# A change to a kernel

A Trainium2 kernel in Tile. Each change is traced through the code before it is run; then its result is given, and at the end why.

## The inputs

From the reference program:

~~~python
D_MODEL = 1024
BATCH = 1
SEQ = 512
DEPTH = 2
PLE_DIM = 256
GRID_W = 64
EPS = 1e-6
ROPE_THETA = 10000.0
HA = 4
DH_A = 64
DV_A = 2 * DH_A
WIDTH_A = HA * DV_A
QBLK = 128
CB = 512
CONV_W = 31
HC = 8
DC = 64
WIDTH_C = HC * DC
NA_KR = 8
NA_KC = 16
D_FF = int(math.ceil(8 * D_MODEL / 3 / 256) * 256)
COLS = [
    HA * 2 * DH_A,
    HA * 2 * DH_A,
    WIDTH_A,
    2 * CB,
    WIDTH_C,
    WIDTH_C,
    WIDTH_C,
    3 * D_MODEL,
]
SPLITS = list(np.cumsum(COLS)[:-1].tolist())
D_IN = int(sum(COLS))
kernel_name = "hybrid_diffattn_conformer_natten_block"
_drawn_inputs = setup_inputs
def setup_inputs(seed: int = 0) -> dict:
    key = jax.random.key(seed)
    ks = iter(jax.random.split(key, 32))
    L, D = DEPTH, D_MODEL
    def nrm(shape, scale):
        return jax.random.normal(next(ks), shape, jnp.float32) * scale
    def gain(shape):
        return 1.0 + nrm(shape, 0.02)
    return {
        "x": nrm((BATCH, SEQ, D), 1.0),
        "p": nrm((DEPTH, BATCH, SEQ, PLE_DIM), 1.0),
        "norm_mix": gain((L, D)),
        "w_in": nrm((L, D, D_IN), D ** -0.5),
        "lam_q1": nrm((L, DH_A), 0.1),
        "lam_k1": nrm((L, DH_A), 0.1),
        "lam_q2": nrm((L, DH_A), 0.1),
        "lam_k2": nrm((L, DH_A), 0.1),
        "subln_g": gain((L, DV_A)),
        "conv_w": nrm((L, CONV_W, 1, CB), CONV_W ** -0.5),
        "conv_b": nrm((L, CB), 0.02),
        "cln_g": gain((L, CB)),
        "cln_b": nrm((L, CB), 0.02),
        "rpb": nrm((L, HC, 2 * NA_KR - 1, 2 * NA_KC - 1), 0.02),
        "w_br_a": nrm((L, WIDTH_A, D), WIDTH_A ** -0.5),
        "w_br_b": nrm((L, CB, D), CB ** -0.5),
        "w_br_c": nrm((L, WIDTH_C, D), WIDTH_C ** -0.5),
        "w_o": nrm((L, D, D), D ** -0.5),
        "norm_ffn": gain((L, D)),
        "w_ffn_gate": nrm((L, D, D_FF), D ** -0.5),
        "w_ffn_up": nrm((L, D, D_FF), D ** -0.5),
        "w_ffn_down": nrm((L, D_FF, D), D_FF ** -0.5),
        "norm_ple": gain((L, D)),
        "w_ple_in": nrm((L, PLE_DIM, D), PLE_DIM ** -0.5),
        "w_ple_gate": nrm((L, D, D), D ** -0.5),
        "norm_final": gain((D,)),
    }
def setup_inputs(seed=0):
    import zlib
    import numpy as np
    out = dict(_drawn_inputs(seed))
    spreads = {}
    factors = {'norm_mix': 2.743,
     'subln_g': 5.781,
     'conv_b': 3.297,
     'cln_g': 5.805,
     'cln_b': 6.187,
     'rpb': 8.0,
     'norm_ffn': 3.454,
     'norm_ple': 8.0,
     'norm_final': 2.804}
    for name, (base, spread) in spreads.items():
        noise = np.random.default_rng([zlib.crc32(name.encode()), seed]).standard_normal(out[name].shape)
        drawn = base * np.exp(spread * noise) if base else spread * noise
        out[name] = __import__('jax').numpy.asarray(drawn.astype(out[name].dtype))
    for name, factor in factors.items():
        out[name] = (out[name] * factor).astype(out[name].dtype)
    return out
~~~

## The kernel

This version passes the check below. Parts that the changes do not touch are left out, as marked.

~~~python
import math
import numpy as np
import concourse.bass as bass
import concourse.bacc as bacc
import concourse.tile as tile
from concourse import mybir
from concourse.bass_utils import run_bass_kernel_spmd
from concourse.masks import make_identity
F32 = mybir.dt.float32
F32R = mybir.dt.float32r
I32 = mybir.dt.int32
AF = mybir.ActivationFunctionType
ALU = mybir.AluOpType
AX = mybir.AxisListType
PSUM = bass.MemoryType.PSUM
DRAM = bass.MemoryType.DRAM
P = 128
L = 2
S = 512
GW = 64
GR = 8
D = 1024
KD = 8
HA = 4
HC = 8
CB = 512
CON3W = 31
HALO = CON3W // 2
NA_KR = 8
NA_KC = 16
NW = 448
KEYS = ((0, 192), (64, 256), (192, 256), (320, 192))
PLE = 256
DFF = 2816
NFB = DFF // P
PARTS = (range(0, 8), range(8, 15), range(15, 22))
EPS = 1e-6
OFF_QA, OFF_KA, OFF_VA, OFF_GLU = 0, 512, 1024, 1536
OFF_QC, OFF_KC, OFF_VC, OFF_G = 2560, 3072, 3584, 4096
FILL = -1.0e30
PAR_L = 8 + 8 + 8 + 1 + 4 + 4 + 4 + 4 * CON3W
PAR = L * PAR_L + 8
WARM = 8
BG = dict(glu=2, natten=1, values=3, diff=1, gatec=2, branchc=2, gateb=4, mergea=4, mergea2=2)
FIRST = (["v"] * 4 + ["pt"] * 2 + ["y", "b"], ["y"] * 5 + ["pt"] * 2 + ["b"])
EARLY = 6
QUARTERS = (2, 4, 6)
ORDER = (0, 2, 4, 6, 1, 3, 5, 7)
GAP = 144
HIGH = 200
WAIT = 3
SOON = 20
VALW = 2
BACC = dict(dynamic_dma_scratch_size=1024)
def lam_init(i):
    return 0.8 - 0.6 * math.exp(-0.3 * i)
class Net:
# ... lines 58 to 64 left out
        self.live = []
# ... lines 66 to 71 left out
    def run(self, gen):
        e = [self.now, gen, self.phase]
        self.live.append(e)
        self.step(e)
        return e
    def step(self, e):
        ph, self.phase = self.phase, e[2]
        try:
            e[0] = self.now + next(e[1])
            e[2] = self.phase
        except StopIteration:
            self.live.remove(e)
        self.phase = ph
    def tick(self):
        self.now += 1
        for e in list(self.live):
            while e in self.live and e[0] <= self.now:
                self.step(e)
        if self.queue and max(self.free, self.queue[0][0]) <= self.now:
            _, gen, ph, gap = self.queue.pop(0)
            self.free = self.now + gap
            old, self.phase = self.phase, ph
            self.run(gen)
            self.phase = old
    def later(self, gen, delay, gap):
        self.queue.append((self.now + delay, gen, self.phase, gap))
    def drain(self, e):
        while e in self.live:
            self.step(e)
    def chunk(self):
        self.chunks += 1
        if self.chunks % 4 == 0:
            self.tick()
    def ready(self, fn):
        if self.rb is not None:
            fn()
        else:
            self.wait.append((self.phase, fn))
    def nm(self, s):
        self.uid += 1
        return f"{self.phase}_{s}_{self.uid}"
    def sb(self, tag, shape, dt=F32, bufs=None):
        return self.pool.tile(shape, dt, name=self.nm(tag), tag=tag, bufs=bufs or self.bufs[tag])
    def parts_of(self, tag, shape, n, dt=F32):
        t = self.sb(tag, [P, n, *shape], dt)
        return [t[:, k] for k in range(n)]
    def ps(self, tag, shape=(P, 512), dt=F32):
        return self.psum.tile(list(shape), dt, name=self.nm(tag), tag=tag, bufs=self.pbufs[tag])
    def act(self, out, in_, func, table=None, **kw):
        i = self.nc.scalar.activation(out, in_, func, **kw)
        if table is not None:
            if table != self.act_set:
                self.act_prev, self.act_now, self.act_set = self.act_now, [], table
            for q in self.act_prev:
                self.tc.add_manual_dep(
                    i.ins, q,
                    mybir.DependencyInfo(mybir.DependencyClass.NoSync, mybir.DependencyReason.DATA),
                    reason="table",
                )
            self.act_now.append(i.ins.name)
        return i
    def tt(self, out, a, b, op):
        return self.nc.vector.tensor_tensor(out, a, b, op)
    def stt(self, out, a, s, b, op0, op1):
        return self.nc.vector.scalar_tensor_tensor(out, a, s, b, op0, op1)
    def split(self, hi, lo, src):
        self.act(hi, src, AF.Copy)
        return self.tt(lo, src, hi.bitcast(F32), ALU.subtract)
    def weights(self, ap, n):
        with self.tc.high_priority(offset=min(self.w_ahead, self.tc.cur_priority - self.p0)):
            raw = self.sb("wr", [P, 1024])
            hi = self.sb("wh", [P, 1024], F32R)
            lo = self.sb("wl", [P, 1024], F32R)
            self.nc.sync.dma_start(raw[:, :n], ap[:, :n])
            self.low = self.split(hi[:, :n], lo[:, :n], raw[:, :n])
        return hi, lo
    def mm3(self, out, wh, wl, ah, al, first, last):
        mm = self.nc.tensor.matmul
        mm(out, wh, ah, start=first, stop=False)
        mm(out, wh, al, start=False, stop=False)
        mm(out, wl, ah, start=False, stop=last)
    def gemm(self, out, ap, acts, first=True, last=True):
        n = len(acts)
        for o in range(0, n, 8):
            c = min(8, n - o)
            wh, wl = self.weights(ap[:, o * P:(o + c) * P], c * P)
            for k in range(c):
                s = slice(k * P, (k + 1) * P)
                h = self.halves(acts[o + k])
                self.mm3(out, wh[:, s], wl[:, s], h[0], h[1],
                         first and o + k == 0, last and o + k == n - 1)
                self.chunk()
    def pair(self, outs, aps, acts):
        n = len(acts)
        ws = [self.weights(ap, n * P) for ap in aps]
        for ks in (range(n - 1), (n - 1,)):
            for out, (wh, wl) in zip(outs, ws):
                for k in ks:
                    s = slice(k * P, (k + 1) * P)
                    self.mm3(out, wh[:, s], wl[:, s], *self.halves(acts[k]), k == 0, k == n - 1)
                    self.chunk()
    def norm(self, sq, n, waits, done, spread=True, eps=None):
        nc = self.nc
        yield waits[0]
        st = self.ps("tr", (P, 4, P))
        for c in range(4):
            nc.tensor.transpose(st[:, c, :], sq[:, c * P:(c + 1) * P], self.ident)
        with self.tc.high_priority(offset=min(200, self.tc.cur_priority - self.p0) if n == D and self.p0 is not None else 0):
            sm = self.sb("sm", [P, 4])
            nc.vector.tensor_reduce(out=sm, in_=st, op=ALU.add, axis=AX.X)
            ms = self.sb("sm", [P, 4])
            if eps is None:
                nc.vector.tensor_scalar(ms, sm, 1.0 / n, EPS, ALU.mult, ALU.add)
            else:
                self.stt(ms, sm, 1.0 / n, eps, ALU.mult, ALU.add)
            col = self.sb("rc", [P, 4])
            nc.gpsimd.tensor_tensor(col, ms, self.power, ALU.pow)
        yield waits[1]
        bc = self.ps("tr", (P, 4, P))
        for c in range(4):
            nc.tensor.transpose(bc[:, c, :], col[:, c:c + 1].to_broadcast([P, P]), self.ident)
        bc = bc.rearrange("p a b -> p (a b)")
        done(col, self.spread(bc) if spread else bc)
    def rows(self, col, rb):
        self.col, self.rb = col, rb
        wait, self.wait = self.wait, []
        for ph, fn in wait:
            old, self.phase = self.phase, ph
            fn()
            self.phase = old
        if self.xin:
            self.renorm = self.run(self.scaled(self.xin))
            self.xin = None
    def scaled(self, xs):
        for k, x in enumerate(xs):
            yield 1
            self.tt(x, x, self.rb, ALU.mult)
            self.hs.append(self.operand(x, self.par(self.i, "mix", k), "h"))
    def main_norm(self, sq, waits=(2, 2), x=None):
        self.col = self.rb = None
        self.xin, self.hs = x, []
        self.run(self.norm(sq, D, waits, self.rows))
    def spread(self, bc):
        r = self.sb("rb", [P, 512])
        self.act(r, bc, AF.Copy)
        return r
    def operand(self, x, g, h):
        if h == "b":
            h = self.sb(h, [P, 512], F32R), self.sb(h, [P, 512], F32R)
        elif isinstance(h, str):
            h = self.sb(h, [P, 2, 512], F32R)
        hi, lo = self.halves(h)
        self.act(hi, x, AF.Copy, scale=g)
        self.low_x = self.stt(lo, x, g, hi.bitcast(F32), ALU.mult, ALU.subtract)
        return h
    def halves(self, h):
        return h if isinstance(h, tuple) else (h[:, 0, :], h[:, 1, :])
    def norm_chunk(self, k, x, g, tag, st):
        if k == KD - 1:
            self.sumsq(k, x, st)
        h = self.operand(x, g, tag)
        if k < KD - 1:
            self.sumsq(k, x, st)
        return h
    def sumsq(self, k, x, st):
        if k == 0:
            st.append(self.sb("ss", [P, 512]))
            self.act(st[0], x, AF.Square)
        else:
            q = self.sb("t", [P, 512])
            self.act(q, x, AF.Square)
            self.tt(st[0], st[0], q, ALU.add)
    def build(self):
        nc, tc, a = self.nc, self.tc, self.a
        self.bufs = dict(wr=3, wh=3, wl=3, h=8, qk=2, kh=2, v=4, pt=2, y=5, z=5, x=4, t=7, rp=4,
                         e=4, a=3, r=2, rb=1, ss=1, sm=8, rc=4, b=2, s=8)
        self.bg, self.w_ahead = BG, 400
        self.pbufs = dict(mm=3, sc=2, tr=2, av=1)
        with tc.tile_pool(name="sb", bufs=1) as self.pool, \
                tc.tile_pool(name="ps", bufs=1, space=PSUM) as self.psum, \
                tc.tile_pool(name="dr", bufs=1, space=DRAM) as dram:
            xs = dram.tile([KD, P, 512], F32, name="xs")
            self.pis = dram.tile([KD, P, 512], F32, name="pis")
# ... lines 255 to 263 left out
        self.parts = self.sb("par", [P, PAR], bufs=1)
# ... lines 265 to 267 left out
        head = self.sb("a", [P, KD + P])
# ... lines 269 to 273 left out
        for _ in range(WARM):
# ... lines 275 to 280 left out
        self.first = [self.ps(tag) for tag in ("mm", "mm", "mm", "sc")]
        h, st = [], []
# ... lines 283 to 311 left out
    def opening_products(self, hi, lo, ah, al):
        mm = self.nc.tensor.matmul
        cols = [slice(m * P, m * P + P) for m in range(len(self.first))]
        for m, ps in enumerate(self.first):
            mm(ps, hi[:, cols[m]], ah, start=True, stop=False)
            if m == 0:
                mm(ps, lo[:, cols[m]], ah, start=False, stop=False)
        for m, ps in enumerate(self.first):
            mm(ps, hi[:, cols[m]], al, start=False, stop=False)
        for m, ps in enumerate(self.first[1:], 1):
            mm(ps, lo[:, cols[m]], ah, start=False, stop=False)
    def small(self):
        for tag in ("ident", "ones"):
            self.sb(tag, [P, P], bufs=1)
        for tag in ("onesr", "zeror"):
            self.sb(tag, [P, P], F32R, bufs=1)
        for tag, n in (("b", 512), ("s", 12), ("sm", 8), ("rc", 4)):
            self.sb(tag, [P, n])
        for tag, n in (("lam", 2 * L), ("nlam", L), ("subg", L), ("power", 4)):
            self.sb(tag, [P, n], bufs=1)
        self.sb("gap", [P, GAP], bufs=1)
    def par(self, i, name, k=0):
        off = {"mix": 0, "ffn": 8, "ple": 16, "sub": 24, "cb": 25, "lg": 29, "lb": 33, "cw": 37}
        c = L * PAR_L + k if name == "fin" else i * PAR_L + off[name] + k
        return self.parts[:, c:c + 1]
    def consts(self):
        nc, a = self.nc, self.a
# ... lines 339 to 367 left out
    def layer(self, i, h, xsrc, xs):
        self.i, self.h = i, h
        zs, cs = [], []
        self.todo = self.taps(zs, cs)
        self.glu(zs)
        if i == 0:
            self.lambdas()
        yc, ya, yb = [], [], []
        sn, sd = {}, {}
        self.natten_in(0, sn, yc)
        self.drain(self.renorm)
        self.h = self.hs
        self.natten_v(sn)
        last = self.glu_last(zs)
        self.natten_in(1, sn, yc)
        next(last)
        self.natten_in(2, sn, yc)
        next(last)
        self.natten_in(3, sn, yc)
        acc, gb = [], []
        self.diff_in(0, sd, ya)
        self.diff_v(0, sd)
        self.diff_in(1, sd, ya)
        self.gate_c(acc, 0)
        self.diff_in(2, sd, ya)
        self.diff_v(1, sd)
        self.diff_in(3, sd, ya)
        for m in range(1, KD):
            self.gate_c(acc, m)
        for m in range(2):
            self.gate_b(gb, m, AF.Copy, None)
        for g in acc + gb:
            self.act(g, g, AF.Sigmoid, table="sigmoid")
        self.branch_c(acc, yc)
        for m in range(2, 4):
            self.gate_b(gb, m, AF.Sigmoid, "sigmoid")
        self.merge_a(ya, acc)
        conv = self.run(self.conv(cs, yb))
        pairs = self.inputs()
        for m in range(4, KD):
            self.gate_b(gb, m, AF.Sigmoid, "sigmoid")
            for n in ((0, 1), (2,), (3,), ())[m - 4]:
                self.input_block(pairs, n)
        self.drain(conv)
        mg = self.merge_b(yb, acc, gb)
        ws = self.pair_weights(4)
        x, h = self.w_o(mg, xsrc)
# ... lines 415 to 417 left out
    def proj(self, col0, tag="mm"):
        if self.first:
            return self.first.pop(0)
        ps = self.ps(tag)
        self.gemm(ps, self.a["w_in"][self.i, col0 // P], self.h)
        return ps
    def glu(self, zs):
        self.phase = "glu"
        if not self.first:
            self.first = [self.ps("mm") for _ in range(2)]
            self.pair(self.first, [self.a["w_in"][self.i, (OFF_GLU + o) // P] for o in (CB, 0)], self.h)
        nc = self.nc
        for j in range(3):
            sg, ta = self.sb("t", [P, 512]), self.sb("t", [P, 512])
            z = self.sb("z", [P, GW + 2 * HALO, GR])
            zs.append(z)
            pg = self.proj(OFF_GLU + CB + j * P, "sc" if self.i == 0 and j == 2 else "mm")
            def gate(pg=pg, sg=sg):
                self.tt(sg, pg, self.rb, ALU.mult)
                self.act(sg, sg, AF.Sigmoid, table="sigmoid")
            self.ready(gate)
            pa = self.proj(OFF_GLU + j * P)
            def value(j=j, pa=pa, sg=sg, ta=ta, z=z):
                self.tt(ta, pa, self.rb, ALU.mult)
                zc = self.gated(z, ta, sg)
                if j:
                    self.background(zc, self.bg["glu"])
            self.ready(value)
    def gated(self, z, a, g):
        nc = self.nc
        zc = self.tt(z[:, HALO:HALO + GW, :].rearrange("p a b -> p (a b)"), a, g, ALU.mult)
        nc.vector.memset(z[:, 0:HALO, 0:1], 0.0)
        nc.vector.memset(z[:, HALO + GW:, GR - 1:GR], 0.0)
        nc.vector.tensor_copy(z[:, 0:HALO, 1:GR], z[:, GW:GW + HALO, 0:GR - 1])
        nc.vector.tensor_copy(z[:, HALO + GW:, 0:GR - 1], z[:, HALO:2 * HALO, 1:GR])
        return zc
    def glu_last(self, zs):
        self.phase = "glu"
        sg = self.sb("t", [P, 512])
        z = self.sb("z", [P, GW + 2 * HALO, GR])
        self.act(sg, self.proj(OFF_GLU + CB + 3 * P), AF.Sigmoid, table="sigmoid")
        yield
        self.phase = "glu"
        self.gated(z, self.proj(OFF_GLU + 3 * P), sg)
        zs.append(z)
        yield
    def taps(self, zs, cs):
        for j, z in enumerate(zs):
            zf = z.rearrange("p a b -> p (a b)")
            c = self.sb("z", [P, 512])
            cs.append(c)
            for d in range(CON3W):
                w = self.par(self.i, "cw", j * CON3W + d)
# ... lines 471 to 476 left out
    def background(self, after, n):
        ph, self.phase = self.phase, "conv"
        for _ in range(n):
            i = next(self.todo, None)
            if i is not None:
                self.tc.add_manual_dep(
                    i.ins, after.ins.name,
                    mybir.DependencyInfo(mybir.DependencyClass.NoSync, mybir.DependencyReason.DATA),
                    reason="background")
        self.phase = ph
    def conv(self, cs, ys):
        self.phase = "conv"
        nc, i = self.nc, self.i
        for _ in self.todo:
            pass
        sm = self.sb("ss", [P, 512])
        self.tt(sm, cs[0], cs[1], ALU.add)
        self.tt(sm, sm, cs[2], ALU.add)
        self.tt(sm, sm, cs[3], ALU.add)
        hi, lo = (self.sb("rp", [P, 512], F32R) for _ in range(2))
        self.split(hi, lo, sm)
        yield 2
        mu = self.ps("tr")
        nc.tensor.matmul(mu, self.ones_r, hi, start=True, stop=False)
        nc.tensor.matmul(mu, self.ones_r, lo, start=False, stop=True)
        st = []
        for j, c in enumerate(cs):
            self.stt(c, mu, -1.0 / CB, c, ALU.mult, ALU.add)
            self.sumsq(j, c, st)
        def done(col, rb):
            for j, c in enumerate(cs):
                self.tt(c, c, rb, ALU.mult)
                sg = self.sb("t", [P, 512])
                self.act(sg, c, AF.Sigmoid, table="sigmoid",
                         scale=self.par(i, "lg", j), bias=self.par(i, "lb", j))
                self.nc.vector.tensor_scalar(c, c, self.par(i, "lg", j), self.par(i, "lb", j),
                                             ALU.mult, ALU.add)
                if j % 2 == 0:
                    two = self.parts_of("qk", [2, 512], 2, F32R)
                y = two[j % 2]
                self.tt(c, c, sg, ALU.mult)
                self.split(y[:, 0, :], y[:, 1, :], c)
                ys.append(y)
        yield from self.norm(st[0], CB, (3, 1), done)
    def values(self, ap, parts):
        mm = self.nc.tensor.matmul
        accs = [self.ps("mm", (P, 2, 256)) for _ in range(2)]
        for o in range(0, KD, 4):
            wh, wl = self.weights(ap[:, o * 256:(o + 4) * 256], 1024)
            both = [(k, t) for k in range(o, o + 4) for t in range(4)]
            if o == 0:
                both.sort(key=lambda kt: kt[1] // 2)
            for n, (k, t) in enumerate(both):
                s = slice((k - o) * 256, (k - o + 1) * 256)
                out = accs[t // 2][:, t % 2, :]
                ts = slice(t * P, (t + 1) * P)
                mm(out, self.h[k][:, 0, ts], wh[:, s], start=k == 0 and t % 2 == 0,
                   stop=False, skip_group_check=True)
                mm(out, self.h[k][:, 0, ts], wl[:, s], start=False, stop=False,
                   skip_group_check=True)
                mm(out, self.h[k][:, 1, ts], wh[:, s], start=False,
                   stop=k == KD - 1 and t % 2 == 1, skip_group_check=True)
                if n % 2:
                    self.chunk()
        vs = []
        for acc in accs:
            v = self.sb("v", [P, 2, 512], F32R)
            for t in range(2):
                for hi, lo, a in parts(v[:, t], acc[:, t]):
                    self.split(hi, lo, a)
            vs.append(v)
        return vs
    def natten_in(self, pr, st, ys):
        self.phase = "natten"
        st4 = self.sb("qk", [P, 4, 512], F32R)
        k2 = self.sb("x", [P, 2, 512], F32R)
        for s, off in enumerate((OFF_QC, OFF_KC)):
            ps = self.proj(off + pr * P)
            f = 1.0 if s else 0.125
            nat, low = self.sb("kh", [P, 512], F32R), self.sb("t", [P, 512], F32R)
            if pr == 0:
                t = low.bitcast(F32)
                self.stt(t, ps, f, self.rb, ALU.mult, ALU.mult)
                ps, f = t, 1.0
            self.act(nat, ps, AF.Copy, scale=f)
            self.background(self.stt(low, ps, f, nat.bitcast(F32), ALU.mult, ALU.subtract),
                            self.bg["natten"])
            self.stack(nat, low, st4[:, 2 * s:2 * s + 2], k2 if s else None)
        ys.append(self.sb("y", [P, 2, 512], F32R))
        for u in range(2):
            self.later(self.natten_unit(pr, u, st4, k2, st, ys[pr]), 6 if pr == 3 else 5 if pr else 11, 2)
    def stack(self, nat, low, one, two):
        for n, part in enumerate((nat, low)):
            for st, r in ((one, 64 * n), (two, 64 - 64 * n)):
                for u in range(2):
                    if st is not None:
                        self.nc.sync.dma_start(st[r:r + 64, u].bitcast(F32),
                                               part[64 * u:64 * u + 64].bitcast(F32))
    def natten_v(self, st):
        self.phase = "natten"
        mm = self.nc.tensor.matmul
        accs = [self.ps(t) for t in ("mm", "mm", "av", "sc")]
        for o in range(0, KD, 2):
            wh, wl = self.weights(self.a["w_vc"][self.i][:, o * 512:(o + 2) * 512], 1024)
            self.background(self.low, self.bg["values"])
            for k in (o, o + 1):
                s = slice((k - o) * 512, (k - o + 1) * 512)
                for t, out in enumerate(accs):
                    hi, lo = (a[:, t * P:(t + 1) * P] for a in self.halves(self.h[k]))
                    mm(out, hi, wh[:, s], start=k == 0, stop=False)
                    mm(out, hi, wl[:, s], start=False, stop=False)
                    mm(out, lo, wh[:, s], start=False, stop=k == KD - 1)
                    self.chunk()
        vs = [self.sb("v", [P, 4, 4, 64], F32R) for _ in range(3)]
        ends = [self.sb("x", [P, 4, 4, 64], F32R) for _ in range(2)]
        for t in (0, 3, 1, 2):
            acc = accs[t]
            a = acc.rearrange("p (a u c) -> p a u c", u=2, c=64)
            for r in range(2):
                if t + r in (0, 4):
# ... lines 597 to 599 left out
                w = w[o:o + 64]
                self.split(w[:, :, 0::3], w[:, :, 1:3], a[64 * r:64 * r + 64])
        for r, w in enumerate(ends):
            self.nc.sync.dma_start(w[64 - 64 * r:P - 64 * r].bitcast(F32), w[64 * r:64 * r + 64].bitcast(F32))
        st["v"] = [w.rearrange("p a b c -> p (a b c)") for w in (*vs, *ends)]
    def natten_unit(self, pr, u, st4, k2, st, y):
        nc, i = self.nc, self.i
        mm = nc.tensor.matmul
        head = 2 * pr + u
# ... lines 609 to 616 left out
        for half, b in enumerate(bs):
# ... lines 618 to 637 left out
        for qt, e in enumerate(es):
            self.act(e, e, AF.Copy, scale=m[:, 8 + qt:9 + qt])
        yield WAIT
        at = lambda t: slice(t * P, (t + 1) * P)
# ... lines 642 to 648 left out
        with sooner():
            self.split(p12[:, 0], p12[:, 1], pt.rearrange("p a b -> p (a b)"))
        pt = self.ps("tr", (P, 4, P))
        turn(pt[:, 0], es[2][:, P:])
# ... lines 653 to 658 left out
        with sooner():
            self.split(p3[:, 0], p3[:, 1], pt[:, :256])
            self.split(pe[:64], pe[64:], pt[:64, 256:])
        yield VALW
        vs = [v[:, head * P:head * P + P] for v in st["v"]]
        av = self.ps(("av", "mm")[u])
        def values(c, v, p, first=False, last=False):
            mm(av[:, c], v, p, start=first, stop=last, skip_group_check=True)
        for k in range(2):
            values(slice(0, 256), vs[0], p12[:, k, :256], first=k == 0)
        for k in range(2):
            values(slice(256, 512), vs[2], p3[:, k])
        for k in range(2):
            values(slice(128, 384), vs[1], p12[:, k, 256:])
        values(at(0), vs[3], pe[:, :P])
        values(at(3), vs[4], pe[:, P:], last=True)
        rs, ro = (slice(0, 64), slice(64, P))[::-1 if u else 1]
        self.split(y[rs, 0], y[rs, 1], av[rs])
        self.tt(y[rs, 1], y[rs, 1].bitcast(F32), av[ro], ALU.add)
    def gate_c(self, acc, m):
        self.phase = "gatec"
        ps = self.proj(OFF_G + 2 * D + m * P)
        if m % 2 == 0:
            acc += self.parts_of("x", [512], 2)
        self.background(self.act(acc[m], ps, AF.Copy), self.bg["gatec"])
    def branch_c(self, acc, ys):
        self.phase = "branchc"
        for m in range(KD):
            ps = self.ps("mm")
            self.gemm(ps, self.a["w_br_c"][self.i, m], ys)
            self.background(self.tt(acc[m], acc[m], ps, ALU.mult), self.bg["branchc"])
    def merge_a(self, ys, acc):
        self.phase = "mergea"
        for m in range(KD):
            ps = self.proj(OFF_G + m * P)
            g = self.sb("t", [P, 512])
            self.background(self.act(g, ps, AF.Sigmoid, table="sigmoid"), self.bg["mergea"])
            pb = self.ps("mm")
            self.gemm(pb, self.a["w_br_a"][self.i, m], ys)
            self.tt(g, g, pb, ALU.mult)
            self.background(self.tt(acc[m], acc[m], g, ALU.add), self.bg["mergea2"])
    def gate_b(self, gs, m, func, table):
        self.phase = "gateb"
        ps = self.proj(OFF_G + D + m * P)
        if m % 2 == 0:
            gs += self.parts_of("v", [512], 2)
        self.background(self.act(gs[m], ps, func, table=table), self.bg["gateb"])
    def merge_b(self, ys, acc, gs):
        self.phase = "mergeb"
        out = []
        for m in range(KD):
            pb = self.ps("mm")
            self.gemm(pb, self.a["w_br_b"][self.i, m], ys)
            self.tt(gs[m], gs[m], pb, ALU.mult)
            self.tt(acc[m], acc[m], gs[m], ALU.add)
            mg = self.sb("y" if m < 5 else "v", [P, 2, 512], F32R)
            self.split(mg[:, 0, :], mg[:, 1, :], acc[m])
            out.append(mg)
        return out
    def scores(self, out, st4, k2, u, qs, ks):
        for n, st in enumerate((st4[:, 2 + u], k2[:, u])):
            self.nc.tensor.matmul(out, st4[:, u, qs], st[:, ks], start=n == 0, stop=n == 1)
    def diff_in(self, head, st, ys):
        self.phase = "diff"
        if head == 0:
            st["tabs"] = []
            for t in range(2):
                c = self.sb("r", [P, 512])
                self.nc.sync.dma_start(c, self.a["rope"][t])
                st["tabs"].append(c)
        st4 = self.sb("qk", [P, 4, 512], F32R)
        k2 = self.sb("x", [P, 2, 512], F32R)
        for s, off in enumerate((OFF_QA, OFF_KA)):
            ps = self.proj(off + head * P)
            raw, rot = self.sb("rp", [P, 512]), self.sb("rp", [P, 512])
            self.act(raw, ps, AF.Copy, scale=1.0 if s else 0.125)
            for b in range(4):
                o = b ^ 1
                self.nc.sync.dma_start(rot[32 * b:32 * b + 32], raw[32 * o:32 * o + 32])
            self.background(self.tt(raw, raw, st["tabs"][0], ALU.mult), self.bg["diff"])
            self.tt(rot, rot, st["tabs"][1], ALU.mult)
            self.tt(raw, raw, rot, ALU.add)
            nat, low = self.sb("kh", [P, 512], F32R), raw.bitcast(F32R)
            self.split(nat, low, raw)
            self.stack(nat, low, st4[:, 2 * s:2 * s + 2], k2 if s else None)
        box = dict(s0=self.sb("sm", [P, 4]))
        for qt in range(4):
            self.later(self.diff_unit(head, qt, st4, k2, st, box, ys), 6 if head else 7, 2)
    def diff_v(self, g, st):
        self.phase = "diff"
        st["v", g] = self.values(self.a["w_va"][self.i, g], lambda v, a: ((v[:, 0:256], v[:, 256:512], a),))
    def diff_unit(self, head, qt, st4, k2, st, box, ys):
        nc, i = self.nc, self.i
        half, t = qt // 2, qt % 2
        box[qt] = self.probs(st4, k2, qt, box["s0"])
        if t == 0:
            return
        yield 3
        ats = [box[2 * half], box[2 * half + 1]]
        pps = []
        for kp in range(2):
            pt = self.ps("tr", (P, 2, 256))
            for u in range(2):
                for t in range(2):
                    kc = 2 * kp + u
                    nc.tensor.transpose(pt[:, u, t * P:(t + 1) * P],
                                        ats[t][:, kc * P:(kc + 1) * P], self.ident)
            pp = self.sb("pt", [P, 2, 2, 256], F32R)
            self.split(pp[:, 0], pp[:, 1], pt)
            pps.append(pp)
        yield 2
        if half == 0:
            box["av"] = self.ps("av")
        av = box["av"]
        cs = slice((head % 2) * P, (head % 2) * P + P)
        for kp in range(2):
            for u in range(2):
                v = st["v", head // 2][kp][:, u].rearrange("p (a b) -> p a b", a=2)
                self.mm3(av[:, half * 256:half * 256 + 256], v[:, 0, cs], v[:, 1, cs],
                         pps[kp][:, 0, u], pps[kp][:, 1, u], kp * 2 + u == 0, kp * 2 + u == 3)
        if half == 0:
            return
        eps = self.sb("sm", [P, 4])
        self.stt(eps, box["s0"], EPS, box["s0"], ALU.mult, ALU.mult)
        o = self.sb("t", [P, 512])
        sq = self.sb("ss", [P, 512])
        self.act(sq, av, AF.Square)
        self.act(o, av, AF.Copy, scale=self.subg[:, i:i + 1])
        def done(col, bc):
            self.tt(o, o, bc, ALU.mult)
            y = self.sb("y", [P, 2, 512], F32R)
            self.split(y[:, 0, :], y[:, 1, :], o)
            ys.append(y)
        yield from self.norm(sq, P, (1, 2), done, spread=False, eps=eps)
    def probs(self, st4, k2, qt, s0):
        nc, i = self.nc, self.i
        qs = slice(qt * P, (qt + 1) * P)
        m = self.sb("s", [P, 10])
        es = []
        for u in range(2):
            sc = self.ps("sc")
            self.scores(sc, st4, k2, u, qs, slice(0, 512))
            nc.vector.tensor_reduce(out=m[:, u:u + 1], in_=sc, op=ALU.max, axis=AX.X, negate=True)
            e = self.sb("e" if u else "a", [P, 512])
            self.act(e, sc, AF.Exp, table="exp", bias=m[:, u:u + 1],
                     accum_out=m[:, 3:4] if u else s0[:, qt:qt + 1])
            es.append(e)
        nc.vector.reciprocal(m[:, 4:5], m[:, 3:4])
        self.stt(m[:, 5:6], m[:, 4:5], self.nlam[:, i:i + 1], s0[:, qt:qt + 1],
                 ALU.mult, ALU.mult)
        self.stt(es[0], es[1], m[:, 5:6], es[0], ALU.mult, ALU.add)
        return es[0]
    def w_o(self, mg, xsrc):
        self.phase = "wo"
        xs, h, st, self.four = [], [], [], []
        self.zs = [self.parts_of("z", [2, 256], 2, F32R) for _ in range(4)]
        for m in range(KD):
# ... lines 816 to 819 left out
            if m == 0:
                both = [self.ps("mm") for _ in range(2)]
                self.pair(both, self.a["w_o"][self.i, 0:2], mg)
            if m < 2:
                ps = both[m]
            else:
                ps = self.ps("mm")
# ... lines 827 to 865 left out
    def seven(self, wg, wu, bs, tags, spare, md, first, fb):
# ... lines 867 to 869 left out
            g, a22 = self.sb("wr", [P, 1024]), self.sb("r", [P, 512])
# ... lines 871 to 880 left out
            def halve(hi, lo, src, names):
                i = self.split(hi, lo, src)
                for q, name in enumerate(names):
                    c = slice(q * 512, q * 512 + 512)
                    ws[name] = (hi[:, c], lo[:, c])
                return i
            wide = lambda: (self.sb("wh", [P, 1024], F32R), self.sb("wl", [P, 1024], F32R))
# ... lines 888 to 890 left out
            low = halve(self.sb("kh", [P, 512], F32R), self.sb("a", [P, 512], F32R), a22, ("a22",))
# ... lines 892 to 898 left out
        A, C, Q = (self.ps(t, (P, 2, 256)) for t in tags)
        def product(out, w, b, first):
            wh, wl = ws[w]
            mm = nc.tensor.matmul
            for k in range(4):
                c = slice(k * P, k * P + P)
                bh, bl = bs[k][b]
                mm(out, wh[:, c], bh, start=first and k == 0, stop=False, skip_group_check=True)
                mm(out, wh[:, c], bl, start=False, stop=False, skip_group_check=True)
                mm(out, wl[:, c], bh, start=False, stop=k == 3, skip_group_check=True)
            self.chunk2()
# ... lines 910 to 913 left out
        head = fb == 0
# ... lines 915 to 941 left out
        def rest(then):
            i = self.act(gg, gg, AF.Silu, table="silu")
            if then is not None:
                self.behind(i, then)
            self.tt(gg, gg, uu, ALU.mult)
            self.held = self.split(*self.halves(md), gg.rearrange("p a b -> p (a b)"))
        self.pending.append(rest)
    def behind(self, i, then):
        self.tc.add_manual_dep(
            i.ins, then.ins.name,
            mybir.DependencyInfo(mybir.DependencyClass.NoSync, mybir.DependencyReason.DATA),
            reason="order",
        )
    def flush(self, then=None):
        while self.pending:
            self.pending.pop(0)(then)
    def chunk2(self):
        self.halfs += 1
        if self.halfs % 2 == 0:
            self.tick()
# ... lines 962 to 965 left out
        st, hn, bs = [], [], self.four
# ... lines 967 to 980 left out
            two = [self.ps(("mm", "sc")[fb % 2 == 0]) for _ in range(2)]
# ... lines 982 to 986 left out
                    ps = self.ps("mm")
# ... lines 988 to 998 left out
    def inputs(self):
        self.phase = "pin"
        pairs = []
        for k in range(2):
            r = self.sb("t", [P, 512])
            self.nc.sync.dma_start(r, self.a["pT"][self.i, k])
            hi, lo = self.sb("e", [P, 512], F32R), self.sb("e", [P, 512], F32R)
            self.split(hi, lo, r)
            pairs.append((hi, lo))
        return pairs
    def input_block(self, pairs, m):
        self.phase = "pin"
        ps = self.ps("sc")
        self.gemm(ps, self.a["w_pi"][self.i, m], pairs)
        o = self.sb("t", [P, 512])
        self.act(o, ps, AF.Copy)
        self.nc.sync.dma_start(self.pis[m], o)
    def pair_weights(self, m):
        self.phase = "pin"
        nc = self.nc
        raw = self.sb("t", [P, 2, 256])
        hi, lo = self.sb("kh", [P, 2, 256], F32R), self.sb("a", [P, 2, 256], F32R)
        with self.tc.high_priority(offset=min(self.w_ahead, self.tc.cur_priority - self.p0)):
            for b in range(2):
                nc.sync.dma_start(raw[:, b], self.a["w_pi"][self.i, m + b])
            self.split(hi, lo, raw)
        return hi, lo
    def input_pair(self, ws, pairs, m):
        self.phase = "pin"
        hi, lo = ws
# ... lines 1029 to 1038 left out
    def embedded(self, m):
        t = self.sb("a", [P, 512])
        self.nc.sync.dma_start(t, self.pis[m])
        return t
# ... lines 1043 to 1046 left out
        hn, st = [], []
# ... lines 1048 to 1052 left out
                pg = self.ps("mm")
            if m == 0:
                nxt = self.ps("mm")
# ... lines 1056 to 1060 left out
            def gate(pg=pg, g=g):
                self.tt(g, pg, self.rb, ALU.mult)
                self.act(g, g, AF.Sigmoid, table="sigmoid")
# ... lines 1064 to 1069 left out
            def rest(m=m, pi=pi, g=g):
                self.tt(g, g, pi, ALU.mult)
                self.tt(x[m], x[m], g, ALU.add)
                if last:
                    hn.append(self.sb("h", [P, 512]))
                    self.act(hn[m], x[m], AF.Copy, scale=self.par(0, "fin", m))
                    self.sumsq(m, x[m], st)
                else:
                    nc.sync.dma_start(xs[m], x[m])
                    hn.append(self.norm_chunk(m, x[m], self.par(i + 1, "mix", m), FIRST[1][m], st))
# ... lines 1080 to 1083 left out
        self.main_norm(st[0], (3, 2), x=x)
        return hn
    def gains(self):
        o = self.ps("tr", (P, 2, P))
        for u in range(2):
            g = self.par(0, "fin", KD - 2 + u)
            self.nc.tensor.transpose(o[:, u], g.to_broadcast([P, P]), self.ident)
        self.gain = self.sb("b", [P, 2 * P])
        self.act(self.gain, o.rearrange("p a b -> p (a b)"), AF.Copy)
    def final(self, h, x, pairs, hn, most):
        nc, i, mm = self.nc, self.i, self.nc.tensor.matmul
        def side_by_side(src, k0, n):
            raw = self.sb("wr", [P, n, 2, P])
            hi, lo = self.sb("wh", [P, n, 2 * P], F32R), self.sb("wl", [P, n, 2 * P], F32R)
            with self.tc.high_priority(offset=self.w_ahead):
                for b in range(2):
                    nc.sync.dma_start(raw[:, :, b], src[KD - 2 + b][:, k0 * P:(k0 + n) * P]
                                      .rearrange("p (a b) -> p a b", b=P))
                self.split(hi, lo, raw.rearrange("p a b c -> p a (b c)"))
            return [(hi[:, k], lo[:, k]) for k in range(n)]
# ... lines 1104 to 1107 left out
        def products(out, ws, acts, t, ks):
            ts = slice(t * P, (t + 1) * P)
            for k in ks:
                hi, lo = self.halves(acts[k])
                a, z = k == 0, k == len(acts) - 1
                mm(out, hi[:, ts], ws[k][0], start=a, stop=False)
                mm(out, hi[:, ts], ws[k][1], start=False, stop=False)
                mm(out, lo[:, ts], ws[k][0], start=False, stop=z)
        def turn(tag, src, t):
            o = self.ps(tag, (P, 4, P))
            for u, a in enumerate(src):
                nc.tensor.transpose(o[:, u], a[:, t * P:(t + 1) * P], self.ident)
            return o.rearrange("p a b -> p (a b)")
# ... lines 1121 to 1152 left out
        def inputs(t):
            pis.append(self.ps("sc", (P, 256)))
            products(pis[t], wi, pairs, t, range(2))
        def chunks(t):
            pair.append(turn("tr", (hn[4], hn[5], x[0], x[1]), t))
        pis = []
        for t in range(4):
            pg = self.ps("mm", (P, 256))
# ... lines 1161 to 1169 left out
            if t == 1:
                sums = self.ps("mm", (P, 4))
                for c in range(4):
                    mm(sums[:, c:c + 1], most[:, c * P:(c + 1) * P], self.ones[:, 0:1],
                       start=True, stop=True)
                part = self.sb("sm", [P, 4])
                nc.vector.tensor_scalar(part, sums, 1.0 / D, EPS, ALU.mult, ALU.add)
# ... lines 1177 to 1190 left out
                store(t - 1)
        for t in (2, 3):
            low.append(turn(places[t], hn[0:4], t))
            store(t)
        return None
def _halves(w):
    b = _blocks(w).reshape(L, NFB, P, KD, P)
    return np.ascontiguousarray(b[:, :, :, ORDER]).reshape(L, NFB, P, D)
def _blocks(w):
    k, m = w.shape[-2:]
    lead = w.shape[:-2]
    n = len(lead)
    w = w.reshape(*lead, k // P, P, m // P, P)
    w = w.transpose(*range(n), n + 2, n + 1, n, n + 3)
    return np.ascontiguousarray(w).reshape(*lead, m // P, P, (k // P) * P)
def _vblocks(w):
    w = w.reshape(L, KD, P, 2, 256).transpose(0, 3, 2, 1, 4)
    return np.ascontiguousarray(w).reshape(L, 2, P, KD * 256)
def _wide(w):
    w = w.reshape(L, KD, P, 512).transpose(0, 2, 1, 3)
    return np.ascontiguousarray(w).reshape(L, P, KD * 512)
def _cols(v):
    v = v.reshape(-1, v.shape[-1])
    return v.reshape(v.shape[0], -1, P).transpose(2, 0, 1).reshape(P, -1)
def _token_order():
    t = np.arange(S)
    return (t % GR) * GW + t // GR
def _rope_tables():
    inv = np.float32(1.0) / (10000.0 ** (np.arange(0, 64, 2) / 64)).astype(np.float32)
    ang = np.arange(S, dtype=np.float32)[:, None] * inv[None, :]
    ang = np.concatenate([ang, ang], axis=-1)
    cos, sin = np.cos(ang), np.sin(ang)
    sin[:, :32] = -sin[:, :32]
    n = _token_order()
    return np.ascontiguousarray(
        np.stack([np.concatenate([c[n].T, c[n].T], axis=0) for c in (cos, sin)])).astype(np.float32)
def _bias_tiles(rpb):
    t = np.arange(S)
    w, r = t // GR, t % GR
    cs = np.clip(w - NA_KC // 2, 0, GW - NA_KC)
    out = np.full((L, HC, 2, P, NW), FILL, dtype=rpb.dtype)
    for qt in range(4):
        q = np.arange(qt * P, (qt + 1) * P)
        k0, n = KEYS[qt]
        k = np.arange(n) + k0
        ro = r[k][None, :] - r[q][:, None] + NA_KR - 1
        co = w[k][None, :] - w[q][:, None] + NA_KC - 1
        ok = (w[k][None, :] >= cs[q][:, None]) & (w[k][None, :] < cs[q][:, None] + NA_KC)
        part = out[:, :, qt // 2, :, NW - n if qt % 2 else 0:NW if qt % 2 else n]
        part[...] = np.where(ok, rpb[:, :, np.where(ok, ro, 0), np.where(ok, co, 0)], part)
    return np.ascontiguousarray(out)
def _first(w):
    c = [OFF_GLU + (0 if m % 2 else CB) + m // 2 * P for m in range(4)]
    w = np.concatenate([w[:, o:o + P] for o in c], axis=1)
    return np.ascontiguousarray(w).reshape(KD, P, 4 * P)
def _layout(v):
    n = _token_order()
    f = {k: np.asarray(a) for k, a in v.items()}
    w_in = f["w_in"]
    par = []
    for i in range(L):
        par += [_cols(f["norm_mix"][i]), _cols(f["norm_ffn"][i]), _cols(f["norm_ple"][i]),
                _cols(f["subln_g"][i]), _cols(f["conv_b"][i]), _cols(f["cln_g"][i]),
                _cols(f["cln_b"][i]),
                f["conv_w"][i, :, 0, :].reshape(CON3W, 4, P).transpose(2, 1, 0).reshape(P, -1)]
    par.append(_cols(f["norm_final"]))
    lam = np.stack([np.stack([f["lam_q1"], f["lam_q2"]]), np.stack([f["lam_k1"], f["lam_k2"]])])
    w_0 = _first(w_in[0])
    return {
        "xT": np.ascontiguousarray(f["x"][0][n].T).reshape(KD, P, S),
        "pT": np.ascontiguousarray(f["p"][:, 0][:, n].transpose(0, 2, 1)).reshape(L, 2, P, S),
        "par": np.ascontiguousarray(np.concatenate(par, axis=1)),
        "lam": np.ascontiguousarray(np.broadcast_to(lam.reshape(1, 2, 2 * L * 64), (P, 2, 2 * L * 64))),
        "rope": _rope_tables(),
        "bias": _bias_tiles(f["rpb"]),
        "head": np.ascontiguousarray(np.concatenate([_cols(f["norm_mix"][0]), w_0[0, :, :P]], axis=1)),
        "w_0": w_0,
        "w_in": _blocks(w_in),
        "w_va": _vblocks(w_in[:, :, OFF_VA:OFF_VA + 512]),
        "w_vc": _wide(w_in[:, :, OFF_VC:OFF_VC + 512]),
        "w_br_a": _blocks(f["w_br_a"]),
        "w_br_b": _blocks(f["w_br_b"]),
        "w_br_c": _blocks(f["w_br_c"]),
        "w_o": _blocks(f["w_o"]),
        "w_fg": _halves(f["w_ffn_gate"]),
        "w_fu": _halves(f["w_ffn_up"]),
        "w_fd": _blocks(f["w_ffn_down"]),
        "w_pi": _blocks(f["w_ple_in"]),
        "w_pg": _blocks(f["w_ple_gate"]),
    }
def kernel(**inputs):
    arrays = _layout(inputs)
    nc = bacc.Bacc("TRN2", target_bir_lowering=False, num_devices=1, **BACC)
    a = {n: nc.dram_tensor(n, x.shape, mybir.dt.from_np(x.dtype), kind="ExternalInput").ap()
         for n, x in arrays.items()}
    a["out"] = nc.dram_tensor("out", (S, D), F32, kind="ExternalOutput").ap()
    with tile.TileContext(nc) as tc:
        Net(nc, tc, a).build()
    r = run_bass_kernel_spmd(nc, [arrays], core_ids=[0])
    o = r.results[0]["out"].reshape(S, D)
    out = np.empty((1, S, D), dtype=o.dtype)
    out[0][_token_order()] = o
    return out
~~~

## The check

Each version is built for the chip and then run in the instruction-level simulator with its race detector on. The run must end, and the outputs must be finite and agree with the reference within bounds. A version can fail by a data race, a semaphore race, a deadlock, NaN or inf, wrong values, a read of memory that it has not written, or a refusal by the build. The simulator fills memory that was never written with NaN and refuses most reads of bytes that still belong to an earlier tile. Tile gives a tile its slot at its first write; tiles of one tag take their slots in the order in which the code first writes them, while other ready work may be reordered; a deadlock over slots is found when the kernel is built.

## Change 1, to the kernel above

~~~diff
--- before.py
+++ after.py
@@ -388,9 +388,9 @@
         self.diff_in(0, sd, ya)
         self.diff_v(0, sd)
         self.diff_in(1, sd, ya)
+        self.diff_v(1, sd)
+        self.diff_in(2, sd, ya)
         self.gate_c(acc, 0)
-        self.diff_in(2, sd, ya)
-        self.diff_v(1, sd)
         self.diff_in(3, sd, ya)
         for m in range(1, KD):
             self.gate_c(acc, m)
@@ -518,32 +518,23 @@
                 self.split(y[:, 0, :], y[:, 1, :], c)
                 ys.append(y)
         yield from self.norm(st[0], CB, (3, 1), done)
-    def values(self, ap, parts):
+    def values(self, ap, half):
         mm = self.nc.tensor.matmul
-        accs = [self.ps("mm", (P, 2, 256)) for _ in range(2)]
-        for o in range(0, KD, 4):
-            wh, wl = self.weights(ap[:, o * 256:(o + 4) * 256], 1024)
-            both = [(k, t) for k in range(o, o + 4) for t in range(4)]
-            if o == 0:
-                both.sort(key=lambda kt: kt[1] // 2)
-            for n, (k, t) in enumerate(both):
-                s = slice((k - o) * 256, (k - o + 1) * 256)
-                out = accs[t // 2][:, t % 2, :]
-                ts = slice(t * P, (t + 1) * P)
-                mm(out, self.h[k][:, 0, ts], wh[:, s], start=k == 0 and t % 2 == 0,
-                   stop=False, skip_group_check=True)
-                mm(out, self.h[k][:, 0, ts], wl[:, s], start=False, stop=False,
-                   skip_group_check=True)
-                mm(out, self.h[k][:, 1, ts], wh[:, s], start=False,
-                   stop=k == KD - 1 and t % 2 == 1, skip_group_check=True)
-                if n % 2:
+        accs = [self.ps("mm") for _ in range(2)]
+        for o in range(0, KD, 2):
+            wh, wl = self.weights(ap[:, o * 512:(o + 2) * 512], 1024)
+            for k in (o, o + 1):
+                s = slice((k - o) * 512, (k - o + 1) * 512)
+                for t, out in enumerate(accs):
+                    hi, lo = (a[:, (2 * half + t) * P:(2 * half + t + 1) * P] for a in self.halves(self.h[k]))
+                    mm(out, hi, wh[:, s], start=k == 0, stop=False)
+                    mm(out, hi, wl[:, s], start=False, stop=False)
+                    mm(out, lo, wh[:, s], start=False, stop=k == KD - 1)
                     self.chunk()
         vs = []
         for acc in accs:
             v = self.sb("v", [P, 2, 512], F32R)
-            for t in range(2):
-                for hi, lo, a in parts(v[:, t], acc[:, t]):
-                    self.split(hi, lo, a)
+            self.split(v[:, 0], v[:, 1], acc)
             vs.append(v)
         return vs
     def natten_in(self, pr, st, ys):
@@ -746,7 +737,7 @@
             self.later(self.diff_unit(head, qt, st4, k2, st, box, ys), 6 if head else 7, 2)
     def diff_v(self, g, st):
         self.phase = "diff"
-        st["v", g] = self.values(self.a["w_va"][self.i, g], lambda v, a: ((v[:, 0:256], v[:, 256:512], a),))
+        st["v", g] = self.values(self.a["w_va"][self.i], g)
     def diff_unit(self, head, qt, st4, k2, st, box, ys):
         nc, i = self.nc, self.i
         half, t = qt // 2, qt % 2
@@ -770,10 +761,10 @@
         if half == 0:
             box["av"] = self.ps("av")
         av = box["av"]
-        cs = slice((head % 2) * P, (head % 2) * P + P)
+        cs = slice(head * P, head * P + P)
         for kp in range(2):
             for u in range(2):
-                v = st["v", head // 2][kp][:, u].rearrange("p (a b) -> p a b", a=2)
+                v = st["v", kp][u]
                 self.mm3(av[:, half * 256:half * 256 + 256], v[:, 0, cs], v[:, 1, cs],
                          pps[kp][:, 0, u], pps[kp][:, 1, u], kp * 2 + u == 0, kp * 2 + u == 3)
         if half == 0:
@@ -1203,9 +1194,6 @@
     w = w.reshape(*lead, k // P, P, m // P, P)
     w = w.transpose(*range(n), n + 2, n + 1, n, n + 3)
     return np.ascontiguousarray(w).reshape(*lead, m // P, P, (k // P) * P)
-def _vblocks(w):
-    w = w.reshape(L, KD, P, 2, 256).transpose(0, 3, 2, 1, 4)
-    return np.ascontiguousarray(w).reshape(L, 2, P, KD * 256)
 def _wide(w):
     w = w.reshape(L, KD, P, 512).transpose(0, 2, 1, 3)
     return np.ascontiguousarray(w).reshape(L, P, KD * 512)
@@ -1266,7 +1254,7 @@
         "head": np.ascontiguousarray(np.concatenate([_cols(f["norm_mix"][0]), w_0[0, :, :P]], axis=1)),
         "w_0": w_0,
         "w_in": _blocks(w_in),
-        "w_va": _vblocks(w_in[:, :, OFF_VA:OFF_VA + 512]),
+        "w_va": _wide(w_in[:, :, OFF_VA:OFF_VA + 512]),
         "w_vc": _wide(w_in[:, :, OFF_VC:OFF_VC + 512]),
         "w_br_a": _blocks(f["w_br_a"]),
         "w_br_b": _blocks(f["w_br_b"]),
~~~

### Trace

1. The hunks, in order.
   - `layer`: `diff_v(1, sd)` and `diff_in(2, ...)` now come before `gate_c(acc, 0)`. This touches PSUM tag "mm" and SBUF tags "v" and "x".
   - `values`: accumulators become two `self.ps("mm")` of [128,512]. It takes two k per weight load and one `split` into each "v" tile.
   - `diff_v`: passes the whole `w_va[i]` and the half `g`.
   - `diff_unit`: `cs` runs over 4 heads and `v = st["v", kp][u]`, so every head reads both halves.
   - Host: `_vblocks` is removed and `w_va` uses `_wide`, shape (L, 128, 4096).

2. Is the product right? `_wide` puts row k*128+p, column c at [p, k*512+c]. `ap[:, o*512:(o+2)*512]` is 1024 columns, which fits the `weights` tiles. For half 1, t=1 the tokens are 384:512, with acc[t] holding tokens on partitions and 512 value columns. The old `both` loop gave key chunk `2*kp+u` to `accs[kp][:, u]`; the new one gives chunk 2*half+t to `st["v", half][t]`. In the unit `kc = 2*kp+u`, so `st["v", kp][u]` is the same chunk. Head columns `head*128` run 0 to 511. `v[:, 0, cs]` is hi and `v[:, 1, cs]` is lo, matching `self.split(v[:, 0], v[:, 1], acc)`. The values agree.

3. Is accumulation sound? Each acc is one full bank, with `start=k == 0` on its first matmul only and `stop` on the last of k=7. The PSUM page of the Trainium skill says `first_mm` clears the bank's bits over the quadrants written. Here a bank has one group, so nothing else is cleared.

4. Does `st["v", 1]` exist when head 0 reads it? Ticks come every 4 chunks. A `gemm` of 8 gives 2 ticks, `diff_in` 4, and the new `values` 8*2=16 chunks, also 4. Set now=0 at the end of `diff_in(0)`. Then `diff_v(0)` covers ticks 1-4, `diff_in(1)` 5-8, `diff_v(1)` 9-12, `diff_in(2)` 13-16. Head 0 units are queued at delay 7: qt0 at 7, qt1 at 9; `yield 3` resumes at 12, `yield 2` at 14. At 14 the key was set after 12. No KeyError.

5. Tag "v", `v=4`. First writes in order: three natten `vs`, D0a and D0b from `diff_v(0)`, D1a and D1b from `diff_v(1)`, then gate_b tiles. D0a takes the fourth slot. D0b, D1a and D1b must each take a natten slot. Every natten unit reads `vs[0]`, `vs[1]`, `vs[2]`, so none of the three is released before the last unit (pr 3, u 1) has done its value matmuls.

6. When does that unit run? `natten_in(3)` ends at -4, and its units have delay 6, gap 2. `natten_in(2)` ended at -10, so its units start at -5 and -3 and leave free=-1. Pr 3 u 0 starts at 2, u 1 at 4. It then has `yield WAIT` (3) and `yield VALW` (2), so `av = self.ps(("av", "mm")[u])` is reached at tick 9 at the earliest. Lines 609 to 637 and others of this unit are left out; further yields there could only make it later. For u=1 the tag is "mm".

7. Tag "mm", 3 slots: which tiles hold them then?
   - `diff_v(0)` acc1: its only reader is the split into D0b, which waits for a natten slot. It is held until the last natten unit is done.
   - `diff_in(1)`: two tiles, read by `self.act(raw, ps, AF.Copy, ...)`. They are released before long.
   - `diff_v(1)` acc0 and acc1: allocated at now=8. Their readers are the splits into D1a and D1b, which also wait for natten slots.

   In the passing order `gate_c(acc, 0)` stood at ticks 9-10 with a single tile, copied out into "x", and `diff_v(1)` came at 14. Natten's tile then found a slot beside acc1 of `diff_v(0)`.

8. Which is written first, `diff_v(1)` acc1 or the natten tile? In `values`, chunk 1 follows acc0's k=0 matmuls and chunk 2 follows acc1's. Tick 9 comes when the count reaches a multiple of 4. The printed blocks of layer 0 before this point contribute 8 per gemm, 32 in `natten_v` and 16 per `values`, all multiples of 4; `opening_products` calls no `chunk`. The initial value of `chunks` and parts of `opening` are left out; with a multiple of 4, tick 9 falls after four chunks of `diff_v(1)`, when k=0 and k=1 of both accs are written. Both accs therefore precede the natten tile in first-write order.

9. The cycle follows. The three "mm" slots go to `diff_v(0)` acc1, `diff_v(1)` acc0 and `diff_v(1)` acc1. The natten tile of pr 3, u 1 is next in order and needs one of them. Each is released only by a split into D0b, D1a or D1b. Each of these needs a natten "v" slot, released only after the matmuls of pr 3, u 1, which write that natten tile. Can reordering of ready work escape? First writes within one tag keep code order, so natten's tile cannot overtake acc1 of `diff_v(1)`. D0b cannot find another slot either: D0a is held for head 0, whose matmuls read both halves and so need D1.

10. Remaining places. Tag "x": `k2(2)` and acc0 can take the two natten slots (`ends`), and k2(3) then takes that of k2(0), released by scores alone; apart from step 9 that resolves. gate_b's first "v" tile is written at about tick 38, while head 3's last reads are at 42. The last Exp, at 37, precedes the sigmoid loop at 40, so the table edges point one way and no second cycle closes there. No remaining use of `_vblocks` is printed.

11. Weighing: values, banks and dictionary order hold. The fault is the slot cycle between "mm" and "v", brought in by `diff_v(1)` moving from tick 14 to tick 8 ahead of the last natten unit. It does not depend on engine timing, only on trace order and the chunk phase. The forecast is a deadlock over slots, found at build.

Verdict before the run: it deadlocks (chance of passing: 14 in 100).

### Result

The version deadlocked.

~~~text
DeadlockException: Deadlock detected!
Tile ffn_r_899_4695 (needed by I-4699, InstDMACopy from kernel.py::868) is waiting for a slot of tag 'r' of pool 'sb' (bufs=2); all of that tag's slots are held by diff_r_239_1315, diff_r_240_1317.
Tile diff_v_300_1647 (needed by I-1648, InstActivation from kernel.py::121) is waiting for a slot of tag 'v' of pool 'sb' (bufs=4); all of that tag's slots are held by diff_v_299_1644, natten_v_130_697, natten_v_131_698, natten_v_132_699.
Tile natten_mm_339_1841 (needed by I-1842, InstMatmult from kernel.py::657) is waiting for a slot of tag 'mm' of pool 'ps' (bufs=3); all of that tag's slots are held by diff_mm_275_1503, diff_mm_334_1821, diff_mm_335_1822.
Tile diff_wh_369_1965 (needed by I-1968, InstActivation from kernel.py::121) is waiting for a slot of tag 'wh' of pool 'sb' (bufs=3); all of that tag's slots are held by diff_wh_346_1870, diff_wh_349_1888, diff_wh_357_1922.
Tile diff_wr_414_2200 (needed by I-2203, InstDMACopy from kernel.py::145) is waiting for a slot of tag 'wr' of pool 'sb' (bufs=3); all of that tag's slots are held by diff_wr_368_1964, diff_wr_381_2042, gatec_wr_398_2128.
If the tiles on a line above must be live at the same time, raise bufs= for their tag or give some of them another tag.
  line 1275, in kernel: with tile.TileContext(nc) as tc:
~~~

## Trying a fix

Step 9 found this cycle: diff_v_300 is D0b, diff_mm_275 is acc1 of diff_v(0), diff_mm_334 and diff_mm_335 are the accumulators of diff_v(1), and natten_mm_339 is the starved tile of pr 3, u 1. Its first write must precede theirs.

~~~diff
--- before.py
+++ after.py
@@ -556,5 +556,5 @@
         ys.append(self.sb("y", [P, 2, 512], F32R))
         for u in range(2):
-            self.later(self.natten_unit(pr, u, st4, k2, st, ys[pr]), 6 if pr == 3 else 5 if pr else 11, 2)
+            self.later(self.natten_unit(pr, u, st4, k2, st, ys[pr]), 5 if pr else 11, 2)
     def stack(self, nat, low, one, two):
         for n, part in enumerate((nat, low)):
~~~

The last natten unit starts at tick 3, not 4, and writes its "mm" tile at tick 8, inside the last gemm of diff_in(1). Only diff_v(0)'s acc1 then waits on tag "v", so a slot is free. Head 0 still reads after diff_v(1) ends. The risks are left-out lines of natten_unit and all four value tiles now outliving gate_b's first "v" write; head 3 needs no "mm" slot, so this should resolve. Chance of passing: 81 in 100.

The patched version passed the check.

The run confirms that one tick cures the cycle and that tag "v" closes no second one; it isolates no left-out line, and the patched version was not run on a chip. The patch keeps the whole change and gives up one tick between the last `stack` and its units. "Its first write must precede theirs" asks too much: preceding `acc1` alone leaves a slot. "head 3 needs no "mm" slot" fits its units; `diff_in(3)` takes two such tiles through `proj`.

## Why change 1 failed

The rule that decides the case is that tiles of one tag are first written in code order, as the section on the check states. A ready natten tile therefore cannot overtake an accumulator written before it in the code.

Before the change, `gate_c(acc, 0)` and `diff_in(2, sd, ya)` stood between `diff_in(1, sd, ya)` and `diff_v(1, sd)`. The last natten unit wrote its tile during them, ahead of both accumulators of `diff_v(1)`.

On a chip. The build stops while the instructions are being ordered, so no program exists and nothing reaches a chip.

The trace in hindsight. Step 9 decided it, resting on steps 5 to 8; the message confirms the three "mm" holders and the "v" holders. Recounted: `values` makes 4 × 2 × 2 = 16 chunks, 4 ticks; head 0 reads at tick 14, with the key set after tick 12. Step 6 rested on left-out lines of `natten_unit`, and step 8 guessed the initial `chunks`. The message settles the order: 1821 and 1822 come before 1841, and the 18 numbers between 1822 and 1841 fit one `weights` call (three tiles, three instructions) and the 12 matmuls of four chunks, as step 8 forecast. Step 10's forecast that gate_b's first "v" tile closes no second cycle held: the patched version leaves that tile on tag "v" and passes.

To carry over. When a producer of PSUM accumulators is moved earlier in a Tile kernel, list which tiles of that tag come before a delayed unit's tile, and check that at least one slot of the tag is free or can be released without waiting for anything that the same unit must do, such as its last read of an SBUF tile.
